# A change to a kernel

A Trainium2 kernel in raw Bass. Each change is traced through the code before it is run; then its result is given, and at the end why.

## The inputs

From the reference program:

~~~python
D_MODEL = 1024
BATCH = 1
SEQ = 512
DEPTH = 1
CHUNK = 64
POOL_WIDTH = D_MODEL // 2
POOL_GROUPS = 4
POOL_GROUP_DIM = POOL_WIDTH // POOL_GROUPS
POOL_WINDOWS = (2, 4, 8, 16)
CONV_WIDTH = D_MODEL // 2
CONV_K = 31
D_FF = 4 * D_MODEL
IN_COLS = POOL_WIDTH + 2 * CONV_WIDTH + 2 * D_MODEL
EPS = 1e-6
NSA_HEADS = 8
NSA_KV_GROUPS = 2
NSA_HPG = NSA_HEADS // NSA_KV_GROUPS
NSA_HEAD_DIM = 64
N_NSA_BRANCH = 3
CMP_LEN = 32
CMP_STRIDE = 16
CMP_HIDDEN = 128
SLC_LEN = 64
SLC_TOPK = 16
WINDOW = 512
Q_BLOCK = 128
FORCE_SCORE = 1.0e4
GLA_HEADS = 4
GLA_DK = 64
GLA_DV = 128
GLA_GATE_RANK = 16
GLA_GATE_TAU = 16.0
GLA_CHUNK = 64
ROPE_THETA = 500000.0
ROPE_DIM = NSA_HEAD_DIM // 4
D_FF_2 = (8 * D_MODEL + 3 * 256 - 1) // (3 * 256) * 256
NEG_INF = -1e30
NSA_Q_COLS = NSA_HEADS * NSA_HEAD_DIM
NSA_KV_COLS = N_NSA_BRANCH * 2 * NSA_KV_GROUPS * NSA_HEAD_DIM
NSA_GATE_COLS = NSA_HEADS * N_NSA_BRANCH
GLA_QK_COLS = GLA_HEADS * GLA_DK
GLA_V_COLS = GLA_HEADS * GLA_DV
def setup_inputs(seed=0):
    out = dict(first_inputs(seed))
    for name, value in second_inputs(seed + 1).items():
        if name != "x":
            out[name + "_2"] = value
    return out
def setup_inputs(seed=0):
    import zlib
    import numpy as np
    out = dict(_drawn_inputs(seed))
    spreads = {}
    factors = {'conv_b': 2.851,
     'conv_ln_b': 5.95,
     'norm_mix_2': 6.48,
     'cmp_pe_k_2': 8.0,
     'cmp_pe_v_2': 38.038,
     'cmp_k_w1_2': 3.97,
     'cmp_k_w2_2': 4.038,
     'gla_gate_b_2': 5.708,
     'gla_norm_2': 8.0,
     'norm_ffn_2': 17.057}
    for name, (base, spread) in spreads.items():
        noise = np.random.default_rng([zlib.crc32(name.encode()), seed]).standard_normal(out[name].shape)
        drawn = base * np.exp(spread * noise) if base else spread * noise
        out[name] = jnp.asarray(drawn.astype(out[name].dtype))
    for name, factor in factors.items():
        out[name] = (out[name] * factor).astype(out[name].dtype)
    return out
~~~

## The kernel

This version passes the check below. Parts that the changes do not touch are left out, as marked.

~~~python
import itertools
import numpy as np
import concourse.bass as bass
from concourse import mybir
from contextlib import ExitStack
P = 128
T = 512
D = 1024
KT = D // P
TT = T // P
POOL_G = 4
CONV_K = 31
# ... lines 13 to 18 left out
GLA_H, GLA_DK, GLA_DV = 4, 64, 128
# ... lines 20 to 40 left out
    def wait(self, eng, back=0):
# ... lines 42 to 77 left out
def build(nc, a, out):
    f32, f32r, bf16 = mybir.dt.float32, mybir.dt.float32r, mybir.dt.bfloat16
    ALU, ACT, AX = mybir.AluOpType, mybir.ActivationFunctionType, mybir.AxisListType
    ADD, SUB, MUL, MAX = ALU.add, ALU.subtract, ALU.mult, ALU.max
    def at(name, shape, dt, kb):
        return nc.alloc_sbuf_tensor_at(name, [P] + shape, dt, offset=16512 + int(kb * KB))
    def f(ap):
        return ap.bitcast(f32)
# ... lines 86 to 142 left out
    def S(name):
        if name not in sems:
            sems[name] = ctx.enter_context(nc.semaphore(name))
        return sems[name]
# ... lines 147 to 163 left out
    N_SLABS = s_at
# ... lines 165 to 206 left out
    A = at("gla_attn", [GLA_H, T], f32, R1 + 16)
# ... lines 208 to 210 left out
    VG = at("v_gla", [TT, GLA_H, GLA_DV], f32, R1 + 40)
# ... lines 212 to 214 left out
    QL, KL = at("q_level", [2, T], f32, R1 + 55), at("k_level", [2, T], f32, R1 + 59)
    QLS, KLS = [at("q_level_even", [2, T], f32, R1), QL], [at("k_level_even", [2, T], f32, R1 + 4), KL]
# ... lines 217 to 221 left out
    ST = at("gla_state", [2, 3, GLA_DV], f32, R1 + 63)
# ... lines 223 to 245 left out
    AHI, ALO = at("ffn_in_hi", [8, 4, T // 2], f32r, R1), at("ffn_in_lo", [8, 4, T // 2], f32r, R1 + 32)
    ASUM = at("ffn_in_sums", [4, 4, T // 2], f32, R1 + 48)
# ... lines 248 to 270 left out
    SCORE = [M[0:2], G[2:4]]
# ... lines 272 to 278 left out
    SIDE = [slice(0, HALF), slice(HALF, T)]
    FFN_ROOT, FFN_RSTD = 5, 3
    SF, N_W = PH["fgate0"][0], 11
    W_SLAB = [PH[f"fgate{w}"][0] - SF for w in range(N_W)]
    W_OF = {W_SLAB[w]: w for w in range(1, N_W)}
    SPLIT_AT = [SF + sum(3 if x in W_OF else 1 for x in range(f_)) for f_ in range(N_SLABS - SF + 1)]
# ... lines 285 to 287 left out
    ORDER = (1, 6, 7, 5, 2, 3, 4)
    JOINS = 8
    U2_AT, U3_AT, U4_AT, C22_AT, C11_AT, C12_AT, C21_AT, SCALED_AT = range(1, 9)
    def done_at(w, p):
        return 7 * (w - 1) + ORDER.index(p) + 1
# ... lines 293 to 300 left out
        before = 16 * sum(PIECES[x] for x in RING_SLABS if x < SF and SLOT[x] == f_ % 3 - 1) if f_ % 3 else 32
# ... lines 302 to 306 left out
    def _(sp):
        for t in range(TT):
            sp.dma_start(XTOK[:, t, :], a["x"][0, t * P:(t + 1) * P, :]).then_inc(S(f"x_loaded{t}"), 16)
        def load(s, pieces):
# ... lines 311 to 319 left out
            if s in PREV:
                sp.wait_ge(S("lo_done"), PREV[s] + 1)
# ... lines 322 to 391 left out
        def ffn_load(f_, pieces):
            if f_ == 0:
                sp.wait_ge(S("block_full"), BLOCKS_BEFORE[PH["wout"][0]])
            elif f_ == 1:
                sp.wait_ge(S("lo_done"), PH["wout"][0] + 4)
# ... lines 397 to 402 left out
        def gate_up_load(w):
            for n, src in enumerate((w_g, w_u)):
                f_ = W_SLAB[w] + n
# ... lines 406 to 424 left out
    def _(pe):
# ... lines 426 to 436 left out
        def slab(s, hi, lo, kts=range(KT), ready=None):
            pe.wait_ge(S("lo_done"), s + 1)
# ... lines 439 to 444 left out
        def first_slab(s, blocks, hi_base, lo_base):
# ... lines 446 to 449 left out
            for w in (hi_of, lo_of):
                if w is lo_of:
                    pe.wait_ge(S("lo_done"), s + 1)
# ... lines 453 to 508 left out
        pe.wait_ge(S("lo_done"), s + 1)
# ... lines 510 to 524 left out
        def half_depth(name, j, hi, lo, first=0, count=4):
            s0, _, b0, _ = PH[name]
            pe.wait_ge(S("lo_done"), s0 + j + 1)
# ... lines 528 to 572 left out
        def half_spread(half, bank):
            rows = slice(64 * half, 64 * half + 64)
# ... lines 575 to 578 left out
        pe.wait_ge(S("lo_done"), PH["wo"][0] + 4)
# ... lines 580 to 591 left out
        def first_up():
            s, m = PH["up0"][0], PH["up0"][2]
            pe.wait_ge(S("lo_done"), s + 2)
# ... lines 595 to 637 left out
        pe.wait_ge(S("lo_done"), PH["down3"][0] + 4)
# ... lines 639 to 660 left out
        def first_in():
            blocks = [(s0, 0, m0), (s0 + 1, 0, m0 + 1), (s0 + 1, P, m0 + 2)]
            pe.wait_ge(S("lo_done"), s0 + 2)
# ... lines 664 to 696 left out
        pe.wait_ge(S("lo_done"), s0 + 3)
# ... lines 698 to 704 left out
        for j in range(2):
            rows = slice(32 * j, 32 * j + 32)
# ... lines 707 to 723 left out
        def level(l):
# ... lines 725 to 730 left out
            for j in range(2):
                banks = take(2 * j), take(2 * j + 1)
                last = TT // 2 - 1 if l < LEVELS else TT - 1
                for c in range(last + 1):
                    cs = slice(c * P, (c + 1) * P)
                    for q in range(2):
                        rows = slice(GLA_DK * q, GLA_DK * q + GLA_DK)
                        keys = KG_TURNED[rows, j, c // 2, :] if l == LEVELS and c % 2 else kl[rows, j, cs]
                        mm = nc.tensor.matmul(banks[q][:, cs], keys, ql[rows, j, cs], start=True, stop=True)
                        if c == last:
                            mm.then_inc(S("level_full"), 1)
        def half(j, b, inside=None, at_kt=0):
            s = s0 + j
            m = BLOCKS_BEFORE[s] + b
            if b == 0:
                pe.wait_ge(S("lo_done"), s + 1)
            gemm(s, m, range(KT), P * b, h(HHI), h(HLO), lambda n: inside() if inside and n == at_kt else None)
        def v_branch(i):
            pe.wait_ge(*evac_at(BLOCKS_BEFORE[s0 + 7] + 3 + 2 * i))
            to_tokens(VS[i], take(0), "vb_T")
        def gate_block(x):
            half(12 + x // 2, x % 2)
        for k in range(8):
            if k in (4, 6):
                half(7 + k // 2, 0, lambda: v_branch(k // 2 - 2), 4)
            elif k < LEVELS:
                half(7 + k // 2, k % 2)
            if k < LEVELS:
                level(k)
        half(10, 1, lambda: level(LEVELS), 2)
        pe.wait_ge(S("kl_ready"), 2 * LEVELS + 2)
        for j in range(2):
            to_tokens(KL[:, j, :], take(j), "k_T")
        half(11, 0)
        misc[0].wait(pe)
        misc[1].wait(pe)
        for j in range(2):
            bank = take(2 + j)
            for c in range(3):
                for q in range(2):
                    hd = 2 * j + q
                    mm = nc.tensor.matmul(bank[q * 64:q * 64 + 64, c * P:(c + 1) * P], KTOK[:, c, hd * 64:hd * 64 + 64],
                                          VG[:, c, hd, :], start=True, stop=True)
            mm.then_inc(S("update_full"), 1)
        half(11, 1)
        misc[2].wait(pe)
        misc[3].wait(pe)
        pe.wait_ge(S("ql_ready"), 2 * LEVELS + 2)
        for j in range(2):
            banks = take(2 * j), take(2 * j + 1)
# ... lines 781 to 793 stand in the diff
            pe.wait_ge(S("gla_sq_ready"), hd + 1)
            bank = take(0) if hd == 0 else bank
            nc.tensor.matmul(bank[32 * hd:32 * hd + 32, :], INV[128][:, 0:32], SQH[hd], start=True, stop=True).then_inc(S("gla_mean"), 1)
        gate_block(2)
        pe.wait_ge(S("gla_rstd"), 1)
        for hd in range(GLA_H):
            nc.tensor.matmul(take((hd + 1) % 4)[:], ONE32[32 * hd:32 * hd + 32, :], RS4[32 * hd:32 * hd + 32, :],
                             start=True, stop=True).then_inc(S("gla_rstd_full"), 1)
        gate_block(3)
        pe.wait_ge(*evac_at(BLOCKS_BEFORE[s0 + 11] + 1))
        gate_block(4)
        pe.wait_ge(S("cmp_loaded"), 16 * 4)
        pe.wait_ge(S("gpsimd_step"), WINDOWS_DONE)
        bank = take(2)
        for j in range(16):
            for kv in range(2):
                mm = nc.tensor.matmul(bank[64 * kv:64 * kv + 64, 0:P], ZP[:, kv, j, :], W1[kv][:, j, :], start=j == 0, stop=j == 15)
        mm.then_inc(S("hidden_full"), 1)
        gate_block(5)
        def gate_part(x, first, last):
            s = s0 + 12 + x // 2
            m, b = BLOCKS_BEFORE[s] + x % 2, x % 2
            if first == 0:
                pe.wait_ge(S("lo_done"), s + 1)
                pe.wait_ge(evac[m % 4], m // 4 + 1)
            for n in range(first, last):
                w, y = ((hi_of, HHI), (hi_of, HLO), (lo_of, HHI))[n % 3]
                mm = nc.tensor.matmul(G[m % 4][:], w(s)[:, n // 3, P * b:P * b + P], y[:, n // 3, :], start=n == 0, stop=n == 23)
            if last == 24:
                mm.then_inc(S("block_full"), 1)
        misc[2].wait(pe)
        nc.tensor.transpose(take(3)[:, 0:P], HX[:], IDENT[:]).then_inc(S("hidden_T"), 1)
        gate_part(6, 0, 8)
        misc[3].wait(pe)
        bank = take(0)
        for g in range(2):
            mm = nc.tensor.matmul(bank[64 * g:64 * g + 64, 0:N_CMP], W2[0][:], HXT[:, g, 0:N_CMP], start=True, stop=True)
# ... lines 831 to 838 left out
        banks = take(2), take(3)
        for g in range(2):
            nc.tensor.matmul(banks[g][:].rearrange("p (t h n) -> p t h n", h=4, n=32), IDENTB[:],
                             CMPMB[:].unsqueeze(2).broadcast_to([P, TT, 4, 32]), start=True, stop=False)
        for t in range(TT):
            for q in range(4):
                o = P * t + 32 * q
                for g in range(2):
                    mm = nc.tensor.matmul(banks[g][:, o:o + N_CMP], QR[64 * g:64 * g + 64, q, t * P:(t + 1) * P],
# ... lines 848 to 860 left out
        def gate_matmuls(first, last):
            for x in range(first, last):
                bl, kt, n = x // 24, x % 24 // 3, x % 3
                m, s = mM + bl, sM + bl // 2
                if x % 48 == 0:
                    pe.wait_ge(S("lo_done"), s + 1)
# ... lines 867 to 878 left out
        def scores(step):
            t, i, q = step // 8, step % 8 // 4, step % 4
            banks, w = SCORE[step % 2], t * P
            if step >= 2:
                pe.wait_ge(S("exp_done"), 2 * step - 2)
            for g in range(2):
                rows = slice(64 * g, 64 * g + 64)
                nc.tensor.matmul(banks[g][:, 0:w + P], QT[rows, q, w:w + P], KR[rows, i, 0:w + P],
# ... lines 887 to 934 left out
        for j in range(4):
            pe.wait_ge(S("lo_done"), s0 + j + 1)
# ... lines 937 to 943 left out
        def right_of(t, tsum, p, pair):
            if p in (5, 6, 4):
                return tsum[:, (5, 6, 4).index(p), pair, :]
            c0 = P * (p in (7, 3))
            return t[:, 2 * pair + (p in (2, 3)), c0:c0 + P]
        def product(w, p):
            f_ = W_SLAB[w]
            pe.wait_ge(S("lo_done"), SPLIT_AT[f_] + PART_OF[p])
            n = done_at(w, p) - 5
            if n >= 0:
                pe.wait_ge(*p_read(n // 7 + 1, ORDER[n % 7]))
            bank, a_ = p_bank(w, p), LEFT_OF[p]
            for pair in range(4):
                hi = right_of(FHI_[f_ % 2], FSUMH[w % 2], p, pair)
                lo = right_of(FLO_[f_ % 3], FSUML[w % 2], p, pair)
                for n, (w_, x) in enumerate(((hi, AHI), (hi, ALO), (lo, AHI))):
                    mm = nc.tensor.matmul(bank[:, 0:HALF], w_, x[:, a_, pair, :], start=pair == 0 and n == 0,
                                          stop=pair == 3 and n == 2)
            mm.then_inc(S("products"), 1)
        def up_block(w, b, between=lambda k: None):
            f_, m = W_SLAB[w] + 1, PH[f"fup{w}"][2] + b
            if b == 0:
                pe.wait_ge(S("lo_done"), SPLIT_AT[f_] + 1)
            pe.wait_ge(evac[m % 4], m // 4 + 1)
            for k in range(KT):
                between(k)
                a_ = 2 * (k % 2)
                for n, (w_, x) in enumerate(((FHI_[f_ % 2], AHI), (FHI_[f_ % 2], ALO), (FLO_[f_ % 3], AHI))):
# ... lines 972 to 974 left out
        def down_block(c, j, b):
            f_ = PH[f"fdown_{c}"][0] - SF + j
            m = PH[f"fdown_{c}"][2] + 4 * j + b
            if b == 0:
                pe.wait_ge(S("lo_done"), SPLIT_AT[f_] + 1)
# ... lines 980 to 984 left out
                for n, (w, x) in enumerate(((FHI_[f_ % 2], ACTH), (FHI_[f_ % 2], ACTL), (FLO_[f_ % 3], ACTH))):
                    mm = nc.tensor.matmul(G[m % 4][:], wide(w)[:, k, P * b:P * b + P], x[:, e, :],
                                          start=k == 0 and n == 0, stop=k == 3 and n == 2)
            mm.then_inc(S("block_full"), 1)
        def last_down(j, b, first, last):
            f_, m = PH["fdown2"][0] - SF + j, PH["fdown2"][2] + 2 * j + b
            if first == 0:
                pe.wait_ge(S("lo_done"), SPLIT_AT[f_] + 1)
                pe.wait_ge(evac[m % 4], m // 4 + 1)
            for n in range(first, last):
                k, (w, x) = n // 3, ((FHI_[f_ % 2], ACTH), (FHI_[f_ % 2], ACTL), (FLO_[f_ % 3], ACTH))[n % 3]
                if j == 0 and n % 3 == 0:
                    pe.wait_ge(S("hlo_ready"), fbase + 16 + k + 1)
                mm = nc.tensor.matmul(G[m % 4][:], w[:, k, P * b:P * b + P], x[:, k, :], start=n == 0, stop=n == 17)
            if last == 18:
                mm.then_inc(S("block_full"), 1)
        def tile(t, k):
            return t[:, 2 * (k % 2):2 * (k % 2) + 2, k // 2, :]
        def first_gate(b, k):
            m = PH["fgate0"][2] + b
            for n, (w_, x) in enumerate(((FHI_[0], AHI), (FHI_[0], ALO), (FLO_[0], AHI))):
                mm = nc.tensor.matmul(G[m % 4][:].rearrange("p (a n) -> p a n", n=HALF), w_[:, k, P * b:P * b + P], tile(x, k),
                                      start=k == 0 and n == 0, stop=k == KT - 1 and n == 2)
            return mm
        pe.wait_ge(S("lo_done"), SPLIT_AT[0] + 1)
        for b in range(2):
            pe.wait_ge(evac[(PH["fgate0"][2] + b) % 4], (PH["fgate0"][2] + b) // 4 + 1)
            for k in range(KT - 1):
                pe.wait_ge(S("ffn_in_lo"), k + 1)
                first_gate(b, k)
        pe.wait_ge(S("ffn_in_lo"), KT)
        for b in range(2):
            first_gate(b, KT - 1).then_inc(S("block_full"), 1)
        pe.wait_ge(S("sq_added"), 3 * KT)
        mean_rows(SQA[:], True, False)
        pe.wait_ge(S("ysq_ready"), 2 * KT)
# ... lines 1021 to 1026 stand in the diff
            for b in range(2):
                up_block(w, b)
            if w in LAST_W[0:4]:
                for j in range(2):
                    for b in range(4):
                        down_block(LAST_W.index(w), j, b)
        last_down(0, 0, 0, 12)
        last_down(0, 1, 0, 12)
        last_down(0, 0, 12, 18)
        last_down(0, 1, 12, 18)
        for j in (1, 2):
            for b in range(2):
                last_down(j, b, 0, 18)
        E_SLAB = N_SLABS - 1 - SF
        def end_block(q):
            half, b = q // 2, q % 2
            pe.wait_ge(evac[(END + q) % 4], (END + q) // 4 + 1)
            cols = slice(half * HALF, (half + 1) * HALF)
            for k in range(6):
                for n, (w, x) in enumerate(((FHI_[E_SLAB % 2], ACTH), (FHI_[E_SLAB % 2], ACTL), (FLO_[E_SLAB % 3], ACTH))):
                    mm = nc.tensor.matmul(GE[q][:, 0:HALF], w[:, k, P * b:P * b + P], x[:, k, cols],
                                          start=k == 0 and n == 0, stop=k == 5 and n == 2)
            mm.then_inc(S("block_full"), 1)
        def end_mean(half, src, start, stop):
            for t in range(2):
                tok = slice((2 * half + t) * P, (2 * half + t + 1) * P)
                mm = nc.tensor.matmul(MEAN_BANKS[half][:, t:t + 1], src[:, tok], INV[1024][:, 0:1],
                                      start=start and t == 0, stop=stop and t == 1)
            return mm
        def out_cols(t, ks):
            for k in ks:
                mm = nc.tensor.transpose(OUT_BANKS[2 * t + k // 4][:, (k % 4) * P:(k % 4 + 1) * P], XG[:, k, t * P:(t + 1) * P], IDENT[:])
            if k % 4 == 3:
                mm.then_inc(S("out_T"), 1)
        pe.wait_ge(S("lo_done"), SPLIT_AT[E_SLAB] + 1)
        for q in range(3):
            end_block(q)
        pe.wait_ge(S("x_gained"), KT + 6)
        pe.wait_ge(S("end_gained"), 2)
# ... lines 1066 to 1091 left out
    def _(act):
# ... lines 1093 to 1205 left out
        for k in range(KT):
# ... lines 1207 to 1215 left out
            cols = SIDE[0] if k >= 6 else slice(0, T)
# ... lines 1217 to 1251 left out
        nc.scalar.activation(RSTD[:], M[2][:], ACT.Copy).then_inc(S("mlp_rstd"), 1)
# ... lines 1253 to 1280 left out
        for k in range(KT):
# ... lines 1282 to 1291 left out
            cols = SIDE[0] if k >= 6 else slice(0, T)
# ... lines 1293 to 1322 left out
        nc.scalar.activation(RSTD[:], M[2][:], ACT.Copy).then_inc(S("mlp_rstd"), 1)
# ... lines 1324 to 1339 left out
        for j in range(2):
            act.wait_ge(read[2 + j], 1)
            same.inc(A_(SQ[j][:], QL[:, j, :], ACT.Abs))
# ... lines 1343 to 1354 left out
        def v_out(hd):
            act.wait_ge(S("v_T"), hd + 1)
            A_(VG[:, :, hd, :], M[hd][:].rearrange("p (c d) -> p c d", d=P), ACT.Copy).then_inc(read[hd], 1)
# ... lines 1358 to 1421 left out
        act.wait_ge(S("gla_out_full"), 4)
# ... lines 1423 to 1510 left out
        def hi_space(f_):
            if f_ == 0:
                act.wait_ge(S("lo_done"), PH["wout"][0] + 3)
# ... lines 1514 to 1517 left out
        def even_hi(f_):
            hi_space(f_)
            act.wait_ge(S("summed"), 2 * W_OF[f_] - 1)
            A_(upper(FHI_[f_ % 2], 0), upper(FRAW[f_ % 3], 0), ACT.Copy).then_inc(S("hi_done"), 1)
        def sums_hi(f_):
            act.wait_ge(S("summed"), 2 * W_OF[f_])
            A_(FSUMH[W_OF[f_] % 2][:], FSUM[W_OF[f_] % 2][:], ACT.Copy).then_inc(S("hi_done"), 1)
        def odd_hi(f_):
            A_(upper(FHI_[f_ % 2], 1), upper(FRAW[f_ % 3], 1), ACT.Copy).then_inc(S("hi_done"), 1)
        def down_hi(f_):
            if f_ < N_SLABS - SF:
                hi_space(f_)
                act.wait_ge(*ffn_raw_full(f_))
                A_(part(FHI_[f_ % 2], SF + f_), part(FRAW[f_ % 3], SF + f_), ACT.Copy).then_inc(S("hi_done"), 1)
        def gained(tile):
            if tile >= 2:
                act.wait_ge(S("ffn_in_part"), tile // 2)
            A_(XGN[:, tile % 2, :], XT[:, tile, :], ACT.Copy, scale=col("norm_ffn_2", tile)).then_inc(S("x_gained"), 1)
        def input_sums_hi(pair):
            act.wait_ge(S("ffn_in_part"), pair + 1)
            A_(AHI[:, 4:8, pair, :], ASUM[:, :, pair, :], ACT.Copy).then_inc(S("ffn_in_hi"), 1)
        for k in range(KT):
            if k in (0, 2, 4):
                split_hi(s0 + k // 2 + 1)
            if k == 6:
                down_hi(0)
            if k == KT - 1:
                A_(TMP16[:, 0:1], EPSB[:], ACT.Sqrt)
                down_hi(1)
            act.wait_ge(*evac_at(b0 + k))
            A_(AHI[:, 2 * (k % 2):2 * (k % 2) + 2, k // 2, :], XT[:, k, :].rearrange("p (a n) -> p a n", n=HALF), ACT.Copy,
               scale=col("norm_ffn_2", k)).then_inc(S("ffn_in_hi"), 1)
            last(k, b0 + k, 0)
            if k in (2, 4):
                gained(k - 2)
                gained(k - 1)
            if k in (3, 5):
                input_sums_hi((k - 3) // 2)
# ... lines 1556 to 1563 stand in the diff
                act.wait_ge(S("joined"), JOINS * (w - 2) + C11_AT)
            A_(JP1[:], p_bank(w, 1)[:, 0:HALF], ACT.Copy).then_inc(S("copied"), 1)
        def gate_tanh(w, b):
            act.wait_ge(S("joined"), JOINS * (w - 1) + SCALED_AT)
            A_(SQ[b][:], FGATE[:, b, :], ACT.Tanh, scale=0.5).then_inc(S("ffn_tanh"), 1)
        def act_hi(w, b):
            act.wait_ge(*evac_at(PH[f"fup{w}"][2] + b))
            A_(ACTH[:, (2 * w + b) % KT, :], FUP[:, b, :], ACT.Copy, scale=0.5).then_inc(S("fhi_ready"), 1)
# ... lines 1572 to 1583 stand in the diff
            f_ = W_SLAB[w]
            down_hi(f_ + 1)
            copy_p1(w)
            if w - 1 not in LAST_W:
                act_hi(w - 1, 1)
            if f_ + 2 in W_OF:
                even_hi(f_ + 2)
                sums_hi(f_ + 2)
            else:
                down_hi(f_ + 2)
            gate_tanh(w, 0)
            gate_tanh(w, 1)
            if f_ + 2 in W_OF:
                odd_hi(f_ + 2)
            act_hi(w, 0)
            if w in LAST_W[0:4]:
                down_hi(f_ + 3)
                act_hi(w, 1)
                even_hi(f_ + 4)
                sums_hi(f_ + 4)
                odd_hi(f_ + 4)
        act_hi(N_W - 1, 1)
        s0, _, b0, _ = PH["fdown2"]
        last = x_square(3 * KT)
        for k in range(6):
            if k % 2 == 0:
                down_hi(s0 - SF + k // 2 + 1)
            last(k, b0 + k, 0)
            A_(XG[:, k, :], XT[:, k, :], ACT.Copy, scale=col("norm_final_2", k)).then_inc(S("x_gained"), 1)
        A_(TMP16[:, 0:1], EPSB[:], ACT.Sqrt)
        def end_square(q):
            act.wait_ge(*evac_at(END + q))
            cols = slice(q // 2 * HALF, (q // 2 + 1) * HALF)
            A_(SQE[:, q % 2, cols], XT[:, 6 + q % 2, cols], ACT.Square).then_inc(S("end_squared"), 1)
        def end_root(half):
            act.wait_ge(S("mean_ready"), 7 + half)
            A_(ROOT_TOK[:, 2 * half:2 * half + 2], MEAN_BANKS[half][:, 0:2], ACT.Sqrt, bias=EPSB[:]).then_inc(S("out_rooted"), 1)
# ... lines 1621 to 1634 left out
    def _(dve):
        V = nc.vector
# ... lines 1637 to 1644 left out
        def split_lo(s):
            if s < N_SLABS:
                dve.wait_ge(S("hi_done"), s + 1)
                V.tensor_tensor(part(lo_of(s), s), part(raw_of(s), s), f(part(hi_of(s), s)), SUB).then_inc(S("lo_done"), SLABS_AT[s])
# ... lines 1649 to 1697 left out
        dve.wait_ge(S("lo_done"), 1)
        for k in range(KT):
            dve.wait_ge(S("hhi_ready"), k + 1)
            V.tensor_tensor(HLO[:, k, :], HN[:, k, :], f(HHI[:, k, :]), SUB).then_inc(S("hlo_ready"), 1)
# ... lines 1702 to 1739 left out
        def pooled(g):
            dve.wait_ge(S("window_summed"), g + 1)
            total, u, w = S2[g % 2], UP[g % 2], 2 << g
            V.scalar_tensor_tensor(PLD[:, g, 16:T], total[:, 32:16 + T], 1.0 / w, u[:, 32:16 + T], MUL, SUB)
# ... lines 1744 to 1747 left out
            V.tensor_tensor(PLD[:, g, 0:16], TMP16[:], u[:, 16:32], SUB).then_inc(S("pooled_ready"), 1)
# ... lines 1749 to 1779 left out
        for g in range(POOL_G):
            dve.wait_ge(S("pool_hi_ready"), g + 1)
            V.scalar_tensor_tensor(PLO[:, g, :], M[g][:], col("pool_scale", g), f(PHI[:, g, :]), MUL, SUB).then_inc(S("pool_lo_ready"), 1)
# ... lines 1783 to 1785 left out
        for c in range(CC):
            V.tensor_tensor(CV[:, c, :], CV[:, c, :], M[0][:], SUB).then_inc(S("centred"), 1)
# ... lines 1788 to 1805 left out
        for c in range(CC):
            dve.wait_ge(S("ln_tanh"), c + 1)
            V.scalar_tensor_tensor(CV[:, c, :], SQ[c % 2][:], 1.0, CV[:, c, :], ADD, MUL).then_inc(S("silu_ready"), 1)
            if c:
                dve.wait_ge(S("chi_ready"), c)
                V.scalar_tensor_tensor(CLO[:, c - 1, :], CV[:, c - 1, :], 0.5, f(CHI[:, c - 1, :]), MUL, SUB).then_inc(S("clo_ready"), 1)
# ... lines 1812 to 1814 left out
        V.scalar_tensor_tensor(CLO[:, CC - 1, :], CV[:, CC - 1, :], 0.5, f(CHI[:, CC - 1, :]), MUL, SUB).then_inc(S("clo_ready"), 1)
# ... lines 1816 to 1819 left out
        def merged_lo(k):
            dve.wait_ge(S("hhi_ready"), KT + k + 1)
            V.scalar_tensor_tensor(HLO[:, k, :], HS[k % 2][:], 0.5, f(HHI[:, k, :]), MUL, SUB).then_inc(S("hlo_ready"), 1)
# ... lines 1823 to 1829 left out
        def merge(name, hi_base, scale):
            s0, n, b0, bps = PH[name]
            for i in range(n // 2):
                for j in range(2):
# ... lines 1834 to 1841 left out
                    for q in range(2):
                        k = 2 * j + q
                        dve.wait_ge(S("hhi_ready"), hi_base + k + 1 + 4 * i)
                        V.scalar_tensor_tensor(HLO[:, k + 4 * i, :], HS[k % 2][:], scale, f(HHI[:, k + 4 * i, :]), MUL, SUB).then_inc(S("hlo_ready"), 1)
# ... lines 1846 to 1848 left out
        for j in range(4):
            if j == 3:
                for i in range(2):
                    s = PH["up0"][0] + 1 + i
                    dve.wait_ge(S("early_hi"), i + 1)
                    V.tensor_tensor(lo_of(s)[:], raw_of(s)[:], f(hi_of(s)[:]), SUB)
# ... lines 1855 to 1886 left out
        for k in range(KT):
            dve.wait_ge(S("hhi_ready"), 2 * KT + k + 1)
            V.scalar_tensor_tensor(HLO[:, k, :], XT[:, k, :], col("norm_mlp_pre", k), f(HHI[:, k, :]), MUL, SUB).then_inc(S("hlo_ready"), 1)
        scaled[0] += KT
        invert_rows(2)
        dve.wait_ge(S("mlp_rstd"), 1)
        def up_evac(ch):
            def evacuate(j, m, i):
# ... lines 1895 to 1898 left out
                V.tensor_tensor(FLO[ch % 2][:, j + 4 * i, :], FF[j % 2][:], f(FHI[ch % 2][:, j + 4 * i, :]), SUB).then_inc(S("hlo_ready"), 1)
# ... lines 1900 to 1913 left out
        for k in range(6):
            if k % 2 == 0:
                split_lo(s0 + k // 2 + 1)
            if k == 4:
                dve.wait_ge(S("early_hi"), 3)
                for lo, raw, hi in zip(small_groups(SMW, 16), small_groups(SMRAW, 0), small_groups(SMW, 0)):
                    V.tensor_tensor(lo, raw, f(hi), SUB)
# ... lines 1921 to 1954 left out
        for k in range(KT):
            dve.wait_ge(S("u_hi_ready"), k + 1)
            V.scalar_tensor_tensor(ULO[:, k, :], XT[:, k, :], col("norm_mix_2", k), f(UHI[:, k, :]), MUL, SUB).then_inc(S("u_lo_ready"), 1)
# ... lines 1958 to 1961 left out
        dve.wait_ge(S("mlp_rstd"), 2)
# ... lines 1963 to 1970 left out
        for k in range(KT):
            dve.wait_ge(S("hhi_ready"), 3 * KT + k + 1)
            V.tensor_tensor(HLO[:, k, :], HN[:, k, :], f(HHI[:, k, :]), SUB).then_inc(S("hlo_ready"), 1)
# ... lines 1974 to 1980 left out
        for j in range(2):
            dve.wait_ge(S("decay_in"), j + 1)
            V.tensor_scalar(QL[:, j, :], M[2 + j][:], col("gla_gate_b_2", j), None, ADD).then_inc(read[2 + j], 1)
# ... lines 1984 to 1987 left out
        for j in range(2):
            dve.wait_ge(S("softplus_ready"), j + 1)
            step.inc(V.scalar_tensor_tensor(QL[:, j, :], QL[:, j, :], 0.0, HS[j][:], ALU.min, SUB))
            step.wait(dve)
            V.tensor_tensor_scan(CUM[:, j, :], RESET[:], QL[:, j, :], 0.0, MUL, ADD).then_inc(S("cum_ready"), 1)
# ... lines 1993 to 1998 left out
        def distance(l):
            n = P >> l if l < LEVELS else P
            at_ = n // 2 - 1 if l < LEVELS else P - 1
            for j in range(2):
# ... lines 2003 to 2006 left out
                V.tensor_tensor(chunks(HS[j][:], n), c, c[:, :, at_:at_ + 1].broadcast_to([P, T // n, n]), SUB).then_inc(S("dd_ready"), 1)
# ... lines 2008 to 2015 left out
        def pick(l):
            for hd in range(GLA_H):
                dve.wait_ge(S("level_full"), 4 * l + hd + 1)
                if l < LEVELS:
                    h = 64 >> l
                    late = A[:, hd, :].rearrange("p (r b x) -> p r b x", r=2, x=2 * h)[:, :, :, h:2 * h]
                    mask = LEVM[:, l, :].rearrange("p (b x) -> p b x", x=h).unsqueeze(1).broadcast_to([P, 2, P // h, h])
                    V.copy_predicated(late, mask, M[hd][:, 0:T // 2].rearrange("p (r b x) -> p r b x", r=2, x=h)).then_inc(read[hd], 1)
                else:
                    for odd in range(2):
                        mask = (LEVM[:, l, ::-1] if odd else LEVM[:, l, :]).unsqueeze(1).broadcast_to([P, 2, P])
                        ins = V.copy_predicated(chunks(A[:, hd, :])[:, odd:TT:2, :], mask, chunks(M[hd][:])[:, odd:TT:2, :])
# ... lines 2028 to 2047 left out
        for j in range(2):
            dve.wait_ge(S("q_decay"), j + 1)
            V.tensor_tensor(QL[:, j, :], QG[:, j, :], SQ[j][:], MUL).then_inc(S("ql_ready"), 1)
        split(12)
        dve.wait_ge(S("chunk_decay"), 2)
        for j in range(2):
            dve.wait_ge(S("update_full"), j + 1)
            u = M[2 + j]
            step.inc(V.tensor_copy(ST[:, j, 0, :], u[:, 0:P]))
            step.wait(dve)
            step.inc(V.scalar_tensor_tensor(ST[:, j, 1, :], ST[:, j, 0, :], EL[:, j, 1:2], u[:, P:2 * P], MUL, ADD))
            step.wait(dve)
            V.scalar_tensor_tensor(ST[:, j, 2, :], ST[:, j, 1, :], EL[:, j, 2:3], u[:, 2 * P:3 * P], MUL, ADD).then_inc(read[2 + j], 1)
# ... lines 2061 to 2101 left out
        for hd in range(GLA_H):
            dve.wait_ge(S("ob_hi_ready"), hd + 1)
            V.scalar_tensor_tensor(OBLO[:, hd, :], OSB[:, hd, :], 0.5, f(OBHI[:, hd, :]), MUL, SUB).then_inc(S("ob_lo_ready"), 1)
        for g in range(2):
# ... lines 2106 to 2112 left out
            V.tensor_tensor(PC[:, :, 4 * g:4 * g + 4, :], x, mx.unsqueeze(3).broadcast_to([P, TT, 4, 32]), SUB).then_inc(read[2 + g], 1)
# ... lines 2114 to 2150 left out
        def oa_lo(t):
            dve.wait_ge(S("oa_hi_ready"), t + 1)
            cols = slice(t * P, (t + 1) * P)
            V.tensor_tensor(OALO[:, :, cols], M[3][:].rearrange("p (q n) -> p q n", n=P), f(OAHI[:, :, cols]), SUB).then_inc(S("oa_lo_ready"), 1)
# ... lines 2155 to 2159 left out
            if s + 1 < STEPS:
                factor(s + 1)
            if s and s % 8 == 0:
                oa_lo(s // 8 - 1)
            probs_copy(s, 1)
            if s + 2 < STEPS:
                row_max(s + 2)
        oa_lo(TT - 1)
        dve.wait_ge(S("lo_done"), PH["branch2"][0] + 1)
        merge("branch2", 4 * KT, 0.5)
        def add_to_x(j, m, i):
            full(m, i, 4)
            x = XT[:, j + 4 * i, :]
            V.tensor_tensor(x, x, G[m % 4][:], ADD).then_inc(evac[m % 4], 1)
        def even_lo(f_):
            dve.wait_ge(S("hi_done"), SPLIT_AT[f_] + 1)
            V.tensor_tensor(upper(FLO_[f_ % 3], 0), upper(FRAW[f_ % 3], 0), f(upper(FHI_[f_ % 2], 0)), SUB).then_inc(S("lo_done"), 1)
        def sums_lo(f_):
            dve.wait_ge(S("hi_done"), SPLIT_AT[f_] + 2)
            V.tensor_tensor(FSUML[W_OF[f_] % 2][:], FSUM[W_OF[f_] % 2][:], f(FSUMH[W_OF[f_] % 2][:]), SUB).then_inc(S("lo_done"), 1)
        def odd_lo(f_):
            dve.wait_ge(S("hi_done"), SPLIT_AT[f_] + 3)
            V.tensor_tensor(upper(FLO_[f_ % 3], 1), upper(FRAW[f_ % 3], 1), f(upper(FHI_[f_ % 2], 1)), SUB).then_inc(S("lo_done"), 1)
        def down_lo(f_):
            if f_ < N_SLABS - SF:
                dve.wait_ge(S("hi_done"), SPLIT_AT[f_] + 1)
                V.tensor_tensor(part(FLO_[f_ % 3], SF + f_), part(FRAW[f_ % 3], SF + f_), f(part(FHI_[f_ % 2], SF + f_)), SUB).then_inc(S("lo_done"), 1)
        X11, X12, X21, X22 = (XGN[:, b, SIDE[half]] for half in range(2) for b in range(2))
        def input_sums(pair):
            dve.wait_ge(S("x_gained"), 2 * pair + 2)
            s1, s2, s3, s4 = (ASUM[:, n, pair, :] for n in range(4))
            step.inc(V.tensor_tensor(s1, X21, X22, ADD))
            V.tensor_tensor(s3, X11, X21, SUB)
            step.wait(dve)
            step.inc(V.tensor_tensor(s2, s1, X11, SUB))
            step.wait(dve)
            V.tensor_tensor(s4, X12, s2, SUB).then_inc(S("ffn_in_part"), 1)
        def input_sums_lo(pair):
            dve.wait_ge(S("ffn_in_hi"), SUMS_HI_AT[pair])
            V.tensor_tensor(ALO[:, 4:8, pair, :], ASUM[:, :, pair, :], f(AHI[:, 4:8, pair, :]), SUB)
        def ffn_in_lo(k):
            dve.wait_ge(S("ffn_in_hi"), TILE_HI_AT[k])
            a_ = slice(2 * (k % 2), 2 * (k % 2) + 2)
            V.scalar_tensor_tensor(ALO[:, a_, k // 2, :], XT[:, k, :].rearrange("p (a n) -> p a n", n=HALF), col("norm_ffn_2", k),
                                   f(AHI[:, a_, k // 2, :]), MUL, SUB).then_inc(S("ffn_in_lo"), 1)
        s0, _, b0, _ = PH["wout"]
        for k in range(KT):
            if k:
                ffn_in_lo(k - 1)
            if k in (0, 2, 4):
                split_lo(s0 + k // 2 + 1)
            if k == 6:
                down_lo(0)
            if k == KT - 1:
                down_lo(1)
            add_to_x(k, b0 + k, 0)
            if k in (3, 5):
                input_sums((k - 3) // 2)
            if k in (4, 6):
                input_sums_lo((k - 4) // 2)
        ffn_in_lo(KT - 1)
        input_sums(2)
        invert_rows(FFN_ROOT)
        fbase = H2 + 2 * KT
        def join(w, p, out_, added):
            dve.wait_ge(S("products"), done_at(w, p))
            V.tensor_tensor(out_, added, p_bank(w, p)[:, 0:HALF], ADD).then_inc(S("joined"), 1)
        def join_u2(w):
            dve.wait_ge(S("copied"), w)
            join(w, 6, JU2[:], JP1[:])
        def join_u3(w):
            dve.wait_ge(S("joined"), JOINS * (w - 1) + U2_AT)
            join(w, 7, JU3[:], JU2[:])
        def join_u4_c22(w):
            join(w, 5, JU4[:], JU2[:])
            dve.wait_ge(S("joined"), JOINS * (w - 1) + U3_AT)
            join(w, 5, FGATE[:, 1, SIDE[1]], JU3[:])
        def join_c11(w):
            join(w, 2, FGATE[:, 0, SIDE[0]], JP1[:])
        def join_c12(w):
            dve.wait_ge(S("joined"), JOINS * (w - 1) + U4_AT)
            join(w, 3, FGATE[:, 1, SIDE[0]], JU4[:])
        def join_c21(w):
            join(w, 4, FGATE[:, 0, SIDE[1]], JU3[:])
        def scale(w):
            dve.wait_ge(S("joined"), JOINS * (w - 1) + C21_AT)
            for b in range(2):
                ins = V.tensor_tensor(FGATE[:, b, :], FGATE[:, b, :], RSTD[:], MUL)
            ins.then_inc(S("joined"), 1)
        def silu(w, b):
            dve.wait_ge(S("ffn_tanh"), 2 * w + b + 1)
            step.inc(V.scalar_tensor_tensor(FGATE[:, b, :], SQ[b][:], 1.0, FGATE[:, b, :], ADD, MUL))
            step.wait(dve)
            step.inc(V.tensor_tensor(FGATE[:, b, :], FGATE[:, b, :], RSTD[:], MUL))
        def gated(w, b):
            m = PH[f"fup{w}"][2] + b
            full(m)
            step.wait(dve)
            V.tensor_tensor(FUP[:, b, :], FGATE[:, b, :], G[m % 4][:], MUL).then_inc(evac[m % 4], 1)
        def act_lo(w, b):
            tile = 2 * w + b
            dve.wait_ge(S("fhi_ready"), F2 + tile + 1)
            V.scalar_tensor_tensor(ACTL[:, tile % KT, :], FUP[:, b, :], 0.5, f(ACTH[:, tile % KT, :]), MUL, SUB).then_inc(S("hlo_ready"), 1)
        def up_lo(f_, half):
            dve.wait_ge(S("hi_done"), SPLIT_AT[f_] + 1)
# ... lines 2265 to 2282 stand in the diff
            f_, open_ = W_SLAB[w], w - 1 not in LAST_W
            if open_:
                gated(w - 1, 1)
                act_lo(w - 1, 0)
            up_lo(f_ + 1, 0)
            join_u2(w)
            up_lo(f_ + 1, 1)
            join_u3(w)
            if open_:
                act_lo(w - 1, 1)
            join_u4_c22(w)
            join_c11(w)
            join_c12(w)
            join_c21(w)
            scale(w)
            if f_ + 2 in W_OF:
                even_lo(f_ + 2)
                sums_lo(f_ + 2)
                odd_lo(f_ + 2)
            else:
                down_lo(f_ + 2)
            silu(w, 0)
            silu(w, 1)
            gated(w, 0)
            if w in LAST_W[0:4]:
                b0 = PH[f"fdown_{LAST_W.index(w)}"][2]
                gated(w, 1)
                act_lo(w, 0)
                down_lo(f_ + 3)
                add_to_x(0, b0, 0)
                act_lo(w, 1)
                add_to_x(1, b0 + 1, 0)
                add_to_x(2, b0 + 2, 0)
                add_to_x(3, b0 + 3, 0)
                even_lo(f_ + 4)
                add_to_x(4, b0 + 4, 0)
                sums_lo(f_ + 4)
# ... lines 2320 to 2331 left out
        def end_add(q):
            full(END + q)
            k, cols = 6 + q % 2, slice(q // 2 * HALF, (q // 2 + 1) * HALF)
# ... lines 2335 to 2350 left out
    def _(pool):
# ... lines 2352 to 2371 left out
        for k in range(KT):
            ins = Q.tensor_tensor(lo_of(0)[:, k, :], raw_of(0)[:, k, :], f(hi_of(0)[:, k, :]), SUB)
        ins.then_inc(S("lo_done"), 1)
# ... lines 2375 to 2394 left out
        def add_squares(n, mean_at, ready):
            pool.wait_ge(S("mean_ready"), mean_at)
            Q.memset(SQA[:], 0.0).then_inc(S("sq_added"), 1)
            for j in range(KT - 1 if n < 3 else KT - 2):
                pool.wait_ge(*ready(j))
                pool.wait_ge(S("sq_added"), KT * n + 1 + j)
                cols = SIDE[0] if n < 2 and j == KT - 2 else slice(0, T)
# ... lines 2402 to 2413 left out
        Q.memset(A[:], 0.0).then_inc(S("gpsimd_prepared"), 1)
# ... lines 2415 to 2441 left out
        pool.wait_ge(S("gla_out_full"), GLA_H)
# ... lines 2443 to 2456 left out
        pool.wait_ge(S("cos_ready"), 2)
        pe0 = ROW0["cmp_pe_k_2"]
        PE_COLS = PV[:, pe0:pe0 + 32].rearrange("p (k j) -> p k j", j=16)
        for i in range(2):
            gstep.inc(Q.tensor_copy(PES[64 * i:64 * i + 64], PE_COLS[64 - 64 * i:128 - 64 * i]))
            gstep.wait(pool)
        gstep.inc(Q.memset(ZP[:].rearrange("p k j (g n) -> p (k j g) n", n=32)[:, :, N_CMP:32], 0.0))
        for kv in range(2):
            pool.wait_ge(*evac_at(mk + kv))
            for g in range(2):
                rows = slice(64 * g, 64 * g + 64)
                sub = RAWC[rows, kv, :].rearrange("p (n j h) -> p h j n", j=8, h=2)
                for h in range(2):
                    pe_cols = (PE_COLS if g == h else PES)[rows, kv, :]
                    for jj in range(2):
                        gstep.wait(pool)
                        gstep.inc(Q.tensor_tensor(ZP[64 * h:64 * h + 64, kv, 8 * jj:8 * jj + 8, 32 * g:32 * g + N_CMP],
                                              sub[:, h, :, jj:jj + N_CMP],
                                              pe_cols[:, 8 * jj:8 * jj + 8].unsqueeze(2).broadcast_to([64, 8, N_CMP]), ADD))
        assert gstep.n == WINDOWS_DONE
        gstep.wait(pool)
        for n in range(2, 6):
            cos_part(n)
        Q.memset(VBD[:], 0.0).then_inc(S("gpsimd_prepared"), 1)
        sM = PH["merge_a"][0]
        def merge_split_lo(s):
            pool.wait_ge(S("hi_done"), s + 1)
            pool.wait_ge(S("lo_done"), s)
            for k in range(0, KT, 2):
                ins = Q.tensor_tensor(lo_of(s)[:, k:k + 2, :], raw_of(s)[:, k:k + 2, :], f(hi_of(s)[:, k:k + 2, :]), SUB)
            ins.then_inc(S("lo_done"), 1)
        for j in range(1, 5):
            merge_split_lo(sM + j)
        merge_sum("branch2", KT, H2 + KT)
        add_squares(2, 5, lambda j: (S("ysq_ready"), KT + j + 1))
        def weight_sums(w):
# ... lines 2493 to 2499 stand in the diff
            gstep.wait(pool)
            Q.tensor_tensor(b12, b22, b12, SUB).then_inc(S("summed"), 1)
            gstep.inc(Q.tensor_tensor(t[:, 1, :, :], b22, t[:, 0, :, :], SUB))
            gstep.wait(pool)
            Q.tensor_tensor(t[:, 2, :, :], b21, t[:, 1, :, :], SUB).then_inc(S("summed"), 1)
        for w in range(1, N_W):
            weight_sums(w)
        add_squares(3, 6, lambda j: (S("ysq_ready"), 2 * KT + j + 1))
        for b in range(2):
            pool.wait_ge(S("end_squared"), b + 1)
            pool.wait_ge(S("sq_added"), 4 * KT - 1 + b)
            Q.tensor_tensor(SQA[:, 0:HALF], SQA[:, 0:HALF], SQE[:, b, 0:HALF], ADD).then_inc(S("sq_added"), 1)
    ctx.close()
_CONSTS = constants()
_OUT = (1, T, D)
def kernel(**inputs):
    import concourse.bacc as _bacc
    from concourse import mybir as _mybir
    from concourse.bass_utils import run_bass_kernel_spmd as _run
    nc = _bacc.Bacc("TRN2", target_bir_lowering=False, num_devices=1)
    arrays = {name: np.ascontiguousarray(v) for name, v in inputs.items()}
    rows = np.concatenate([np.asarray(inputs[name]).reshape(-1, P) for name, _ in ROWS])
    conv_rows = np.asarray(inputs["conv_w"])[0].reshape(CONV_K * CC, P)
    setup = np.zeros((P, 3, P), np.float32)
    setup[:, 0], setup[:len(rows), 1], setup[:len(conv_rows), 2] = np.eye(P), rows, conv_rows
    arrays["setup"] = setup.reshape(P, -1)
    arrays.update(_CONSTS)
    aps = {}
    for name, v in arrays.items():
        aps[name] = nc.dram_tensor(f"in_{name}", v.shape, _mybir.dt.from_np(v.dtype), kind="ExternalInput").ap()
    out = nc.dram_tensor("out", _OUT, _mybir.dt.float32, kind="ExternalOutput").ap()
    build(nc, aps, out)
    r = _run(nc, [{f"in_{name}": v for name, v in arrays.items()}], core_ids=[0])
    return r.results[0]["out"]
~~~

## The check

Each version is built for the chip and then run in the instruction-level simulator with its race detector on. The run must end, and the outputs must be finite and agree with the reference within bounds. A version can fail by a data race, a semaphore race, a deadlock, NaN or inf, wrong values, a read of memory that it has not written, or a refusal by the build. The simulator fills memory that was never written with NaN and refuses most reads of bytes that still belong to an earlier tile. The race detector takes semaphore waits and drains, with what follows from them, as order. Queue order serves between TensorE's matmuls and transposes, except in the row-tile case below; on another engine it does not order a compute instruction's write after an earlier compute instruction's read, whatever the distance. It also counts as data races, when nothing orders them, two engines on one PSUM bank and 32-partition quadrant, reads included; two matmuls from different row tiles of one tiling mode into one bank and quadrant; and two Pool instructions in which different Q7 cores both read or both write the same 16 partitions, the cores being counted from each operand's start partition. A wait on an engine's compute instruction covers its earlier compute instructions. Most reads of SBUF or PSUM bytes last written under another tensor's name are refused, padding included.

## Change 1, to the kernel above

~~~diff
--- before.py
+++ after.py
@@ -781,13 +781,14 @@
             for c in range(TT):
                 cs = slice(c * P, (c + 1) * P)
                 for q in range(2):
-                    mm = nc.tensor.matmul(banks[q][:, cs], VG[:, c, 2 * j + q, :], A[:, 2 * j + q, cs], start=True, stop=c == 0)
+                    nc.tensor.matmul(banks[q][:, cs], VG[:, c, 2 * j + q, :], A[:, 2 * j + q, cs], start=c == 0, stop=False)
+            for c in range(1, TT):
+                cs = slice(c * P, (c + 1) * P)
                 for q in range(2):
-                    if c:
-                        mm = nc.tensor.matmul(banks[q][:, cs], ST[64 * q:64 * q + 64, j, c - 1, :], QL[64 * q:64 * q + 64, j, cs],
-                                              start=False, stop=True)
-                        if c == TT - 1:
-                            mm.then_inc(S("gla_out_full"), 1)
+                    mm = nc.tensor.matmul(banks[q][:, cs], ST[64 * q:64 * q + 64, j, c - 1, :], QL[64 * q:64 * q + 64, j, cs],
+                                          start=False, stop=c == TT - 1)
+                    if c == TT - 1:
+                        mm.then_inc(S("gla_out_full"), 1)
         gate_block(0)
         gate_block(1)
         for hd in range(GLA_H):
@@ -1021,6 +1022,7 @@
         mean_rows(SQ[1][:], False, True).then_inc(S("mean_ready"), 1)
         up_block(0, 0, lambda k: spread_rstd(M[1], FFN_ROOT) if k == 3 else None)
         up_block(0, 1)
+        pe.wait_ge(S("mlp_rstd"), FFN_RSTD)
         for w in range(1, N_W):
             for p in ORDER:
                 product(w, p)
@@ -1556,8 +1558,14 @@
         gained(4)
         gained(5)
         root_of_rows(6, FFN_ROOT)
+        even_hi(2)
+        input_sums_hi(2)
+        gained(6)
+        gained(7)
+        sums_hi(2)
         act.wait_ge(S("rstd_spread"), FFN_ROOT)
         A_(RSTD[:], M[1][:], ACT.Copy).then_inc(S("mlp_rstd"), 1)
+        input_sums_hi(3)
         def copy_p1(w):
             act.wait_ge(S("products"), done_at(w, 1))
             if w > 1:
@@ -1572,12 +1580,6 @@
         for b in range(2):
             act.wait_ge(*evac_at(PH["fgate0"][2] + b))
             A_(SQ[b][:], FGATE[:, b, :], ACT.Tanh, scale=0.5).then_inc(S("ffn_tanh"), 1)
-            input_sums_hi(2 + b)
-            if b == 0:
-                gained(6)
-                gained(7)
-        even_hi(2)
-        sums_hi(2)
         odd_hi(2)
         act_hi(0, 0)
         for w in range(1, N_W):
@@ -2265,18 +2267,18 @@
             ins = V.tensor_tensor(upper(FLO_[f_ % 3], half), upper(FRAW[f_ % 3], half), f(upper(FHI_[f_ % 2], half)), SUB)
             if half:
                 ins.then_inc(S("lo_done"), 1)
+        even_lo(2)
+        input_sums_lo(2)
+        input_sums(3)
+        sums_lo(2)
         dve.wait_ge(S("mlp_rstd"), FFN_RSTD)
         for b in range(2):
             m = PH["fgate0"][2] + b
             full(m)
             V.tensor_tensor(FGATE[:, b, :], G[m % 4][:], RSTD[:], MUL).then_inc(evac[m % 4], 1)
-        input_sums_lo(2)
-        input_sums(3)
         input_sums_lo(3)
         silu(0, 0)
         silu(0, 1)
-        even_lo(2)
-        sums_lo(2)
         odd_lo(2)
         gated(0, 0)
         for w in range(1, N_W):
@@ -2493,7 +2495,7 @@
             f_ = W_SLAB[w]
             pool.wait_ge(*ffn_raw_full(f_))
             if w == 2:
-                pool.wait_ge(S("lo_done"), SPLIT_AT[W_SLAB[1]] + 1)
+                pool.wait_ge(S("ffn_in_part"), 4)
             raw, t = FRAW[f_ % 3], FSUM[w % 2]
             b11, b12, b21, b22 = (raw[:, k:KT:2, c:c + P] for k in range(2) for c in (0, P))
             gstep.inc(Q.tensor_tensor(t[:, 0, :, :], b12, b11, SUB))
~~~

### Trace

**Step 1. Hunks in order.**
- PE, GLA output: the `VG`×`A` matmuls of all four chunks go first with `start=c == 0, stop=False`. The `ST`×`QL` matmuls follow. It touches `banks[q]` and `gla_out_full`.
- PE: a new `pe.wait_ge(S("mlp_rstd"), FFN_RSTD)` before the product loop.
- ACT: `even_hi(2)`, `input_sums_hi(2)`, `gained(6)`, `gained(7)` and `sums_hi(2)` move ahead of the `RSTD` copy. `input_sums_hi(3)` goes just after it. Buffers `FHI_[0]`, `AHI`, `XGN`, `FSUMH[1]`; semaphores `hi_done`, `ffn_in_hi`, `x_gained`.
- ACT: the old places of these calls are removed.
- DVE: `even_lo(2)`, `input_sums_lo(2)`, `input_sums(3)` and `sums_lo(2)` move ahead of the `mlp_rstd` wait. `input_sums_lo(3)` and `odd_lo(2)` stay behind it. Buffers `FLO_[2]`, `ALO`, `ASUM`, `FSUML[1]`; semaphores `lo_done`, `ffn_in_part`.
- Pool, `w == 2`: the wait on `lo_done` becomes `ffn_in_part >= 4`.

**Step 2. GLA output accumulation.** Do chunks 1 to 3 still get the right base? For j=0, q=0 the c=0 matmul with `start=True` clears the written bits of the whole bank on all four quadrants, then writes columns 0:128. At c=1, columns 128:256 have clear bits, so `start=False` overwrites and sets them, as the Trainium skill's PSUM page describes. c=2 and c=3 go the same way. Then `ST[...,0]` adds to columns 128:256, and so on up to c=3. Column block 0 receives no state term, as before. `stop` reaches each bank only at c=3, and `last_mm` has no effect on the bits.

Two matmuls, q=0 and q=1, increment at c=3 for each j, which gives 4, matching `act.wait_ge(S("gla_out_full"), 4)`. Bank q receives only row tile 64q besides the full-height matmuls, so no new pair of row tiles shares a bank. The values are unchanged.

**Step 3. Semaphore counts after the ACT move.** `ffn_in_hi` still counts eight tiles, with pairs 0 and 1 inside that loop, then pair 2, then pair 3. `hi_done` still steps even, sums, odd for slab 2. `x_gained` reaches 6 after `gained(5)` and 8 after `gained(7)`. `ffn_in_part` is 3 after `input_sums(2)` and 4 after `input_sums(3)`. The constants still match.

**Step 4. Is there a cycle?** ACT `even_hi(2)` needs `summed >= 1` and `sums_hi(2)` needs 2. Both come from Pool `weight_sums(1)`, which skips the `w == 2` wait and follows `add_squares(2, ...)`. The first gate blocks have finished on PE before the `mean_ready` that leads to the root, so the release of `FHI_[0]` does not depend on later ACT work. The lines of `hi_space` that wait for slab 2 are left out, as are the loads of slab 2.

ACT `input_sums_hi(2)` needs `ffn_in_part >= 3`, issued by DVE before `invert_rows`. DVE `input_sums(3)` needs `x_gained >= 8`, and DVE `sums_lo(2)` needs `sums_hi(2)`. Both are ahead of ACT's `rstd_spread` wait. PE spreads at k == 3 of `up_block(0, 0)`, needing only the inverted rows. `mlp_rstd` then rises, and ACT `input_sums_hi(3)` finds `ffn_in_part` at 4. No cycle appears in the printed lines.

**Step 5. Pool wait at w == 2.** The old wait on `even_lo(2)` came after `input_sums(3)`, so it covered the last reads of `XGN`. The new value 4 is incremented by the last instruction of `input_sums(3)`, so it covers the same reads. It no longer covers `silu(0, 1)`, but `SQ`, `FGATE` and `RSTD` are live in every later w, so `FSUM[0]` can hardly share their bytes. The address of `FSUM` is left out.

For w=3, `FSUM[1]` is reused. Its raw slab sits in the slot of slab 3, whose `up_lo` follows `sums_lo(2)` on DVE. The load waits themselves are not printed.

**Step 6. The new PE wait.** Which reader does it protect? `spread_rstd(M[1], ...)` fills `M[1]` and ACT copies it into `RSTD`, incrementing `mlp_rstd`. For the first four products `n = done_at(w, p) - 5` is -4, -3, -2, -1, so they have no `p_read` wait. The new wait orders the `M[1]` read before them. It covers ACT only up to that `RSTD` copy.

**Step 7. What did `lo_done` cover for the products?** Neither `input_sums_lo(2)` nor `input_sums_lo(3)` has a `then_inc`. Their writes to `ALO[:, 4:8, pair, :]` reach PE only through a later DVE increment. Before the change, `even_lo(2)` and `sums_lo(2)` followed both, so `lo_done >= SPLIT_AT[2] + 1` covered all of `ALO`. Through DVE's `ffn_in_hi` waits it also covered `AHI[:, 4:8]`.

DVE order now is `even_lo(2)`, `input_sums_lo(2)`, `input_sums(3)`, `sums_lo(2)`, wait `mlp_rstd`, two `FGATE` multiplies, `input_sums_lo(3)`, two `silu`, `odd_lo(2)`. `lo_done` therefore reaches SPLIT_AT[2]+2 before `input_sums_lo(3)` has been issued.

**Step 8. First products of w=1.** `product(1, 1)` uses a plain A quadrant, stored in rows 0:4 and guarded by `ffn_in_lo >= KT`, and B11. Next is `product(1, 6)`. `right_of` takes `FSUMH[1]` and `FSUML[1]` for p in (5, 6, 4), so its weights are complete at part 2, `sums_lo(2)`. Its left operand is a sum: `join_u2` adds product 6 to product 1, which is S2·T2 of the seven-product scheme, with S2 from `s2`, row 5 of `AHI` and `ALO`. The table entries `PART_OF[6]` and `LEFT_OF[6]` are left out, but the three-part signalling and the algebra point to 2 and 5.

At pair=3 this product reads `AHI[:, 5, 3, :]` and `ALO[:, 5, 3, :]`. The writers are ACT `input_sums_hi(3)`, issued after the `mlp_rstd` increment, and DVE `input_sums_lo(3)`, issued after DVE's own `mlp_rstd` wait.

**Step 9. Does any other PE wait close it?** The `evac` waits of `up_block(0, 0)` and `up_block(0, 1)` refer to blocks evacuated in the `wout` loop. `mlp_rstd >= 5` stops one ACT instruction short of `input_sums_hi(3)`. Product 6 has no `p_read` wait, and product 7 needs only slab 2's even part. Product 5 needs only sums. The first wait covering `input_sums_lo(3)` is on part 3, `odd_lo(2)`, for product 2. Products 6, 7 and 5 read pair 3 with nothing ordering the writes before them.

**Step 10. What shows?** PE has the rest of `up_block(0, 0)` and all of `up_block(0, 1)` to stream after the spread, so the bytes have probably landed by then and the values may be correct. The race detector goes by order, not by time.

**Step 11. Weighing.** The GLA regrouping, counts, slots and waits for progress hold. The fault is the lost cover of `input_sums_hi(3)` and `input_sums_lo(3)` against `product(1, 6)`, present on every schedule. The remaining doubt lies in the unprinted `PART_OF`. The forecast is a data race on `AHI`/`ALO` row 5, pair 3.

Verdict before the run: it fails with a data race (chance of passing: 12 in 100).

### Result

The version failed with a data race.

~~~text
RaceCondition: Single-core race (core 0)
READ(ffn_in_hi_192) without proper synchronization with prior op WRITE(ffn_in_hi_192) which is Activation instruction #608, but this READ is only synchronized with Activation instructions through #607.
Prior Instruction I-10174 : ACT Activation wait:S[ffn_in_part]>=4 out=[dt.float32r@ffn_in_hi_192_set+4864:[[8192, 128], [1024, 4], [1, 256]]] in=[dt.float32@ffn_in_sums_194_set+768:[[4096, 128], [1024, 4], [1, 256]], 0, 1, 0] func=ActivationFunctionType.Copy  update:S[ffn_in_hi]++1
Current Instruction I-6657 :  PE Matmult out=[dt.float32@misc1_set:[[512, 128], [1, 256]]] in=[dt.float32r@ffn_in_hi_192_set+5888:[[8192, 128], [1, 256]], dt.float32r@ffn_sums_hi1_208_set+896:[[1536, 128], [1, 128]]] start_tensor_calc=False stop_tensor_calc=False tile_size=(128, 128) tile_position=(0, 0) 
~~~

## Trying a fix

Steps 7 to 9 found it. The `Matmult` I-6657, writing `misc1`, reads `AHI` row 5, pair 3; `input_sums_hi(3)` is Activation #608, I-10174, and PE is ordered only through #607. Both pair-3 splits must precede `sums_lo(2)`, whose `lo_done` increment then covers them.

~~~diff
--- before.py
+++ after.py
@@ -1564,7 +1564,7 @@
         gained(7)
         sums_hi(2)
+        input_sums_hi(3)
         act.wait_ge(S("rstd_spread"), FFN_ROOT)
         A_(RSTD[:], M[1][:], ACT.Copy).then_inc(S("mlp_rstd"), 1)
-        input_sums_hi(3)
         def copy_p1(w):
             act.wait_ge(S("products"), done_at(w, 1))
@@ -2271,4 +2271,5 @@
         input_sums_lo(2)
         input_sums(3)
+        input_sums_lo(3)
         sums_lo(2)
         dve.wait_ge(S("mlp_rstd"), FFN_RSTD)
@@ -2277,5 +2278,4 @@
             full(m)
             V.tensor_tensor(FGATE[:, b, :], G[m % 4][:], RSTD[:], MUL).then_inc(evac[m % 4], 1)
-        input_sums_lo(3)
         silu(0, 0)
         silu(0, 1)
~~~

DVE waits for `input_sums_hi(3)` before `input_sums_lo(3)`, so part 2 of slab 2 covers both writes for products 6, 7 and 5. No count changes. ACT now waits for `ffn_in_part` at 4 before the `RSTD` copy, but `input_sums(3)` needs only `gained(7)`, already issued, so no cycle appears. The likely reliance on part 2 rests on the unprinted `PART_OF`, and left-out aliases could hide another race. A pass is the more probable outcome. Chance of passing: 85 in 100.

The patched version passed the check.

The pass confirms that placing both pair-3 splits before `sums_lo(2)` restores the order, which cures the fault in the simulator; the patched version was not run on a chip. It gives up part of the change: the `RSTD` copy now stands behind `input_sums_hi(3)`. The forecast's "needs only `gained(7)`" holds for the wait of `input_sums(3)` itself, but DVE first passes the waits of `even_lo(2)` and `input_sums_lo(2)`, which earlier ACT calls meet. Its "must precede" is too strong: an increment on `input_sums_lo(3)`, with a PE wait for it before product 6, would also order both writes.

## Why change 1 failed

What protected these lines before the change was DVE order: `even_lo(2)` and `sums_lo(2)` followed `input_sums_lo(3)`, so `lo_done` carried both writes to PE. The rule comes from the message and the Trainium skill's overview: engines order only through semaphores. A chip is exposed to stale operands too. How often is not run; the rest of `up_block(0, 0)` and `up_block(0, 1)` probably hide it.

The trace in hindsight. Steps 7 to 9 decided it.

Step 5 holds for w=3: "Its raw slab sits in the slot of slab 3". The first two down slabs come after w=3, giving `W_SLAB[2]` = 4 (slot 1) and `W_SLAB[3]` = 6 (slot 0, that of slab 3). This is derived; `PH` and `LAST_W` are unprinted.

Step 9 misstates the count in "`mlp_rstd >= 5`": `FFN_ROOT, FFN_RSTD = 5, 3` makes the wait `mlp_rstd >= 3`, and 5 is `FFN_ROOT`. Its conclusion, one ACT instruction short, stands.

Step 8 took `LEFT_OF[6]` and `PART_OF[6]` from algebra. The message confirms row 5, and both the failure and the pass fit part 2. The patched version keeps the GLA regrouping and the Pool wait, and it passed with both in place, though no run tested either alone. Step 10's "may be correct" stays not run.

To carry over. When a split is moved past instructions without an increment of their own, list every write that the moved instruction's semaphore used to cover. Then check that each consumer is still ordered after every one of those writes, by its own wait or through a chain of waits. One increment can cover two engines: DVE's `lo_done` also covers the ACT write that DVE waited for.
